# A change to a kernel

A Trainium2 kernel in raw Bass. Each change is traced through the code before it is run; then its result is given, and at the end why.

## The inputs

From the reference program:

~~~python
D_MODEL = 1024
BATCH = 1
SEQ = 256
DEPTH = 2
HEAD_DIM = 64
ATT_WIDTH = D_MODEL // 2
ATT_HEADS = ATT_WIDTH // HEAD_DIM
SG_WIDTH = D_MODEL // 4
SG_GROUPS = 4
SG_GROUP_DIM = SG_WIDTH // SG_GROUPS
CONV_WIDTH = D_MODEL // 4
MIX_WIDTH = ATT_WIDTH + SG_WIDTH + CONV_WIDTH
Q_OFF = 0
K_OFF = Q_OFF + ATT_WIDTH
V_OFF = K_OFF + ATT_WIDTH
SGU_OFF = V_OFF + ATT_WIDTH
SGV_OFF = SGU_OFF + SG_WIDTH
CA_OFF = SGV_OFF + SG_WIDTH
CG_OFF = CA_OFF + CONV_WIDTH
IN_COLS = CG_OFF + CONV_WIDTH
MOBA_BLOCK = 256
MOBA_TOPK = 3
Q_CHUNK = 128
SG_CHUNK = 128
CONV_TAPS = 31
ROPE_THETA = 10000.0
N_EXPERTS = 16
N_EXPERT_GROUPS = 4
EXPERTS_PER_GROUP = N_EXPERTS // N_EXPERT_GROUPS
TOP_K = 2
D_EXPERT = D_MODEL // 2
LN_EPS = 1e-5
NEG = -1e30
DEEPNORM_ALPHA = (2.0 * DEPTH) ** 0.25
DEEPNORM_BETA = (8.0 * DEPTH) ** -0.25
kernel_name = "hymba_moba_gmlp_conformer_grouped_moe"
_drawn_inputs = setup_inputs
def setup_inputs(seed: int = 0) -> dict:
    key = jax.random.key(seed)
    ks = jax.random.split(key, 24)
    f32 = jnp.float32
    nrm = lambda k, shape, sc: jax.random.normal(k, shape, f32) * sc
    gain = lambda k, shape: 1.0 + 0.02 * jax.random.normal(k, shape, f32)
    return {
        "x": jax.random.normal(ks[0], (BATCH, SEQ, D_MODEL), f32),
        "ln_in_g": gain(ks[1], (D_MODEL,)),
        "ln_in_b": nrm(ks[2], (D_MODEL,), 0.02),
        "w_in": nrm(ks[3], (DEPTH, D_MODEL, IN_COLS), D_MODEL ** -0.5),
        "w_out": nrm(ks[4], (DEPTH, MIX_WIDTH, D_MODEL), MIX_WIDTH ** -0.5 * DEEPNORM_BETA),
        "sg_ln_g": gain(ks[5], (DEPTH, SG_WIDTH)),
        "sg_ln_b": nrm(ks[6], (DEPTH, SG_WIDTH), 0.02),
        "sg_w": nrm(ks[7], (DEPTH, SG_GROUPS, SG_CHUNK, SG_CHUNK), SG_CHUNK ** -0.5),
        "sg_b": gain(ks[8], (DEPTH, SG_GROUPS, SG_CHUNK)),
        "conv_w": nrm(ks[9], (DEPTH, CONV_TAPS, CONV_WIDTH), CONV_TAPS ** -0.5),
        "conv_b": nrm(ks[10], (DEPTH, CONV_WIDTH), 0.02),
        "conv_ln_g": gain(ks[11], (DEPTH, CONV_WIDTH)),
        "conv_ln_b": nrm(ks[12], (DEPTH, CONV_WIDTH), 0.02),
        "ln_mix_g": gain(ks[13], (DEPTH, D_MODEL)),
        "ln_mix_b": nrm(ks[14], (DEPTH, D_MODEL), 0.02),
        "w_router": nrm(ks[15], (D_MODEL, N_EXPERTS), D_MODEL ** -0.5),
        "router_bias": nrm(ks[16], (N_EXPERTS,), 0.01),
        "w_gate": nrm(ks[17], (DEPTH, N_EXPERTS, D_MODEL, D_EXPERT), D_MODEL ** -0.5),
        "w_up": nrm(ks[18], (DEPTH, N_EXPERTS, D_MODEL, D_EXPERT), D_MODEL ** -0.5),
        "w_down": nrm(ks[19], (DEPTH, N_EXPERTS, D_EXPERT, D_MODEL), D_EXPERT ** -0.5 * DEEPNORM_BETA),
        "ln_ffn_g": gain(ks[20], (DEPTH, D_MODEL)),
        "ln_ffn_b": nrm(ks[21], (DEPTH, D_MODEL), 0.02),
    }
def setup_inputs(seed=0):
    import zlib
    import numpy as np
    out = dict(_drawn_inputs(seed))
    spreads = {}
    factors = {'sg_ln_g': 14.596,
     'sg_ln_b': 17.202,
     'sg_b': 4.627,
     'conv_b': 3.012,
     'conv_ln_g': 4.413,
     'conv_ln_b': 8.0}
    for name, (base, spread) in spreads.items():
        noise = np.random.default_rng([zlib.crc32(name.encode()), seed]).standard_normal(out[name].shape)
        drawn = base * np.exp(spread * noise) if base else spread * noise
        out[name] = __import__('jax').numpy.asarray(drawn.astype(out[name].dtype))
    for name, factor in factors.items():
        out[name] = (out[name] * factor).astype(out[name].dtype)
    return out
~~~

## The kernel

This version passes the check below. Parts that the changes do not touch are left out, as marked.

~~~python
import math
from contextlib import ExitStack
import numpy as np
import concourse.bass as bass
from concourse import mybir
ALU = mybir.AluOpType
ACT = mybir.ActivationFunctionType
AX_X = mybir.AxisListType.X
F32 = mybir.dt.float32
BF16 = mybir.dt.bfloat16
I32 = mybir.dt.int32
F32R = mybir.dt.float32r
P = 128
SEQ = 256
TB = SEQ // P
D = 1024
KC = D // P
DEPTH = 2
HD = 64
# ... lines 20 to 23 left out
CV = 256
CB = CV // P
# ... lines 26 to 30 left out
DE = 512
FC = DE // P
PAIRS = EXPERTS // 2
SLOTS = 64
ROUNDS = SEQ // SLOTS
EPS = 1e-5
NEG = -1e30
ALPHA = (2.0 * DEPTH) ** 0.25
# ... lines 39 to 48 stand in the diff
TURNS = GROUP * PAIR_UNITS // RING
ITERS = PAIRS // GROUP
assert GROUP * PAIR_UNITS % RING == 0
# ... lines 52 to 55 left out
OUT_CHUNKS = [4, 5, 6, 7, 0, 1, 2, 3]
SPLITS = 4
LN_TILES = 4 * TB
COL_NORMS = 2 * DEPTH
def constants():
    t = np.zeros((P, T_COLS), np.float32)
    half = HD // 2
    inv = (10000.0 ** (-np.arange(half, dtype=np.float64) / half)).astype(np.float32)
    ang = np.arange(SEQ, dtype=np.float32)[:, None] * inv[None, :]
    for b in range(TB):
        t[:, T_COS + b * half:T_COS + (b + 1) * half] = np.cos(ang[b * P:(b + 1) * P].astype(np.float64))
        t[:, T_SIN + b * half:T_SIN + (b + 1) * half] = np.sin(ang[b * P:(b + 1) * P].astype(np.float64))
    t[:, T_IOTA:T_IOTA + SLOTS] = 1 + np.arange(SLOTS)
# ... lines 69 to 75 left out
def trunk(nc, x, ln_in_g, ln_in_b, w_in, w_out, sg_ln_g, sg_ln_b, sg_w, sg_b, conv_w, conv_b,
          conv_ln_g, conv_ln_b, ln_mix_g, ln_mix_b, w_router, router_bias, w_gate, w_up, w_down,
          ln_ffn_g, ln_ffn_b, table, out):
    with ExitStack() as ctx:
        def sb(name, shape, dt=F32):
            return ctx.enter_context(nc.sbuf_tensor(name, [P] + shape, dt))
        def sem(name):
            return ctx.enter_context(nc.semaphore(name))
        bank = [ctx.enter_context(nc.psum_tensor(f"bank{i}", [P, BANK], F32)) for i in range(8)]
        ring = sb("ring", [RING, UNIT])
# ... lines 86 to 91 left out
        xT = xT_area[:, :].rearrange("p (c t) -> p c t", c=KC)
# ... lines 93 to 106 left out
        cv_ln = sb("cv_ln", [DEPTH, 2, CV])
# ... lines 108 to 148 left out
        hidT = area_b[:, 1536:2048].rearrange("p (c s) -> p c s", c=FC)
# ... lines 150 to 159 left out
        w_split = [nc.alloc_sbuf_tensor_at(f"w_split{i}", [P, 2, BANK], F32R,
                                           offset=area_a_at + i * 4096 if i < 3 else area_b_at + 8192)
                   for i in range(SPLITS)]
        xe = nc.alloc_sbuf_tensor_at("xe", [P, KC, GROUP * P], F32, offset=xT_at)
        pick = nc.alloc_sbuf_tensor_at("pick", [P, TB, GROUP * P], F32R, offset=area_a_at + 8192)
# ... lines 165 to 170 left out
        iota = tab[:, T_IOTA:T_IOTA + SLOTS]
# ... lines 172 to 180 left out
        landed = [sem(f"landed{i}") for i in range(RING)]
        first_half_in = sem("first_half_in")
        used = sem("used")
# ... lines 184 to 209 left out
        v0_pe = sem("v0_pe")
# ... lines 211 to 225 left out
        w_lo_ready = sem("w_lo_ready")
# ... lines 227 to 241 left out
        class Pass:
            def __init__(self, name, used_sem, landed_sems, unit0, used0, pair0, rounds):
                self.unit0 = unit0
                self.load0 = unit0 if rounds == 1 and name == "main" else 0
# ... lines 246 to 251 stand in the diff
        def moe_sems(name):
            return {k: sem(f"{name}_{k}") for k in (
                "pick", "pick_w", "gathered", "xe", "pick_t", "back", "slot_gate", "silu", "hid", "hid_t", "hidT",
                "down_half", "y_hi", "y_lo", "comb", "added", "stats", "renumber")}
        main_sems = moe_sems("moe")
        passes = []
        for l in range(DEPTH):
# ... lines 259 to 265 stand in the diff
        def unit_at(n):
            return ring[:, n % RING, :]
        def wait_unit(pe, n):
            pe.wait_ge(landed[n % RING], 16 * (n // RING + 1))
# ... lines 270 to 273 left out
        def _(sp):
            for b in range(TB):
                sp.dma_start(h[:, b, :], x[0, b * P:(b + 1) * P, :]).then_inc(x_in[b], 16)
            sp.dma_start(tab[:, :], table[:, 0:T_BEFORE]).then_inc(table_in, 16)
            for i, (src_in, src_mix, src_ffn) in enumerate(((ln_in_g, ln_mix_g, ln_ffn_g), (ln_in_b, ln_mix_b, ln_ffn_b))):
                sp.dma_start(col_par[:, 0, i, :], src_in.rearrange("(p c) -> p c", c=KC)).then_inc(col_par_in, 16)
                sp.dma_start(col_par[:, 1::2, i, :], src_mix.rearrange("l (p c) -> p l c", c=KC)).then_inc(col_par_in, 16)
                sp.dma_start(col_par[:, 2::2, i, :], src_ffn[0:DEPTH - 1].rearrange("l (p c) -> p l c", c=KC))\
                  .then_inc(col_par_in, 16)
            def load_setup():
                sp.dma_start(ln_par[:, 0, :], bcast_row(ln_in_g, D)).then_inc(par_in, 16)
                sp.dma_start(ln_par[:, 1, :], bcast_row(ln_in_b, D)).then_inc(par_in, 16)
                sp.dma_start(taps_rows[0:DEPTH * TAPS, :], conv_w.rearrange("l k c -> (l k) c")).then_inc(setup_in, 16)
                sp.dma_start(taps_rows[DEPTH * TAPS:, :], conv_b).then_inc(setup_in, 16)
                sp.dma_start(sgb_rows, sg_b.rearrange("l g t -> (l g) t")).then_inc(setup_in, 16)
                sp.dma_start(sgw_rows, sg_w.rearrange("l g t s -> t (l g) s")).then_inc(setup_in, 16)
            def load_small():
                sp.dma_start(orders, table[:, T_BEFORE:T_COLS]).then_inc(small_in, 16)
                sp.wait_ge(pool_const, 4)
                sp.dma_start(w_rt[:, :, 0:EXPERTS], w_router.rearrange("(p c) n -> p c n", c=KC)).then_inc(small_in, 16)
                sp.dma_start(r_bias[:, :], bcast_row(router_bias, EXPERTS)).then_inc(small_in, 16)
                for dst, g, s in ((sg_ln, sg_ln_g, sg_ln_b), (cv_ln, conv_ln_g, conv_ln_b)):
                    for i, src in enumerate((g, s)):
                        sp.dma_start(dst[:, :, i, :],
# ... lines 298 to 315 stand in the diff
                    for u in range(PAIR_UNITS):
# ... lines 317 to 335 stand in the diff
                        load_small()
                load_pairs(l, main, PAIRS, 0, 0)
                sp.wait_ge(routed, l + 1)
                n = sp.value_load(fullest[0:1, l:l + 1], min_val=0, max_val=SEQ)
                with sp.If(n > SLOTS):
                    sp.wait_ge(used, (l + 1) * LAYER_UNITS)
                    sp.sem_inc(more.used, RING)
                    with sp.Fori(0, ROUNDS - 1) as rnd:
                        with sp.Fori(0, ITERS) as it:
                            load_pairs(l, more, GROUP, rnd, it)
                    sp.wait_ge(more.used, RING + (ROUNDS - 1) * PAIRS * PAIR_UNITS)
            for b in range(TB):
                sp.wait_ge(result_ready, b + 1)
                sp.dma_start(out[0, b * P:(b + 1) * P, :], h[:, b, :]).then_inc(out_done, 16)
            sp.wait_ge(out_done, 16 * TB)
        @block.tensor
        def _(pe):
# ... lines 353 to 365 left out
            def keep_clock(at, n):
                for _ in range(n):
                    pe.matmul(bank[at][:, :], ones_bf[:, :], ones_bf[:, :].unsqueeze(1).to_broadcast([P, 4, P]),
                              start=True, stop=True)
            def turn(src, b):
                for half in range(2):
                    dst = bank[2 * b + half]
                    for c in range(4):
                        mm = pe.transpose(dst[:, c * P:(c + 1) * P], src[:, b, 4 * half + c::KC], ident)
# ... lines 375 to 380 left out
                                       start=c < 4, stop=c >= 4)
                mm.then_inc(shift_pe, 1)
            def wait_xT(l, stage, b):
# ... lines 384 to 394 stand in the diff
            def product(l, i, b):
                n, k0 = i // KC, i % KC
                if k0 % 4 == 0:
                    pe.wait_ge(x_lo_ready, 2 * TB * l + TB * (k0 // 4) + b + 1)
                pe.wait_ge(w_lo_ready, 2 * KC * l + i + 1)
                w = w_split[i % SPLITS]
# ... lines 401 to 407 stand in the diff
                return mm
            def rows_slab(n, banks):
                for b in range(TB):
                    block_slab(n, b, bank[banks[b]])
            def experts(l, ps, pairs, rnd, it):
                s = ps.s
                pairs_before = rnd * PAIRS + it * GROUP
                groups_before = rnd * ITERS + it
                def nth(name, j, k=1, per=1):
                    pe.wait_ge(s[name], pairs_before * per + ((ps.pair0 + j) * per + k))
                def nth_group(name, g, k, per):
# ... lines 419 to 426 stand in the diff
                        if c >= 2:
                            nth_group("xe", g, c - 1, KC)
                        elif c == 0 and g:
                            nth("back", GROUP * g - 1)
                            nth("slot_gate", GROUP * g - 1)
                        for b in range(TB):
                            if c == 0:
                                nth_group("pick", g, b + 1, TB)
                            for part in (n_hi, n_lo):
                                mm = pe.matmul(bank[c % 2][:, :], part[:, b, c::KC], pick[:, b, :],
                                               start=b == 0 and part is n_hi, stop=b == TB - 1 and part is n_lo)
                        mm.then_inc(s["gathered"], 1)
                def turn_pick(j):
                    nth("pick_w", j)
                    for b in range(TB):
                        mm = pe.transpose(bank[j % 2][:, b * P:(b + 1) * P], pick_w[:, b, :], ident)
# ... lines 443 to 458 stand in the diff
                def turn_hid(j):
                    nth("hid", j)
                    for c in range(FC):
                        mm = pe.transpose(bank[2][:, c * P:(c + 1) * P], hid[:, c::FC], ident)
# ... lines 463 to 481 stand in the diff
                        if k == 0:
                            nth("back", j)
                        if b == 0:
# ... lines 485 to 487 left out
                        elif j:
                            nth("added", j - 1, k + 3, 4)
                        for part in (y_hi, y_lo):
                            mm = pe.matmul(bank[(7, 4)[k % 2]][:, :], back[:, b, :], part[:, n * BANK:(n + 1) * BANK],
                                           start=part is y_hi, stop=part is y_lo)
                        mm.then_inc(s["comb"], 1)
                gather(0, range(0, 4))
                for j in range(pairs):
# ... lines 496 to 505 left out
                    if (j + 1) % GROUP == 0 and j + 1 < pairs:
                        gather((j + 1) // GROUP, range(0, 4))
# ... lines 508 to 511 left out
            for l in range(DEPTH):
                u0 = l * LAYER_UNITS
                for b in range(TB):
# ... lines 515 to 543 stand in the diff
                        for hp in range(HEADS // 2):
                            mm = pe.transpose(bank[2 * i + b][:, hp * P:(hp + 1) * P],
# ... lines 546 to 552 stand in the diff
                for par in range(2):
                    pe.matmul(bank[6 + par][:, :], ident_bf[:, :],
                              mask_bf[:, P:2 * P].unsqueeze(1).to_broadcast([P, 4, P]), start=True, stop=False,
# ... lines 556 to 578 left out
                for b in range(TB):
                    pe.wait_ge(sgv_ready, TB * l + b + 1)
                    for g in range(GROUPS):
# ... lines 582 to 588 stand in the diff
                        src = prob0[:, 4 * g + i, :] if g < 2 else prob1[:, 2 * g - 4 + i // 2, (i % 2) * P:(i % 2 + 1) * P]
                        mm = pe.transpose(bank[(g + 6) % 8][:, i * P:(i + 1) * P], src, ident)
                    mm.then_inc(probT_pe, 1)
# ... lines 592 to 617 left out
                for c in range(2 * KC - SPLITS):
                    for b in range(TB):
                        product(l, c, b)
                for b in range(TB):
                    for c in range(2 * KC - SPLITS, 2 * KC):
# ... lines 623 to 627 left out
                for b in range(TB):
                    pe.wait_ge(norm_ready, 2 * TB * l + TB + b + 1)
                    turn(normal, b)
                    if b == 0 and l == 0:
                        shift_strips()
                    elif b == 0:
                        keep_clock(5, KEEP_MIX)
                    wait_xT(l, 2, b)
                    for c in range(KC):
                        q = c % 4 * STRIP
                        mm = pe.matmul(bank[4 + 2 * b][q:q + STRIP, 0:P], w_rt_gain[:, l, c, :],
                                       xT[:, c, b * P:(b + 1) * P], start=c < 4, stop=c >= 4)
# ... lines 640 to 657 left out
                main, more = passes[l]
                pe.wait_ge(n_hi_ready, TB * (l + 1))
                pe.wait_ge(n_lo_ready, TB * (l + 1))
                experts(l, main, PAIRS, 0, 0)
                with pe.If(n > SLOTS):
                    with pe.Fori(0, ROUNDS - 1) as rnd:
                        with pe.Fori(0, ITERS) as it:
                            experts(l, more, GROUP, rnd, it)
        @block.scalar
        def _(act):
# ... lines 668 to 671 left out
            def scaled_columns(stage, norm, parts):
                for b, half in parts:
                    act.wait_ge(tr_pe, 4 * stage + 2 * b + half + 1)
                    for i in range(4):
                        c = 4 * half + i
                        ins = act.activation(xT[:, c, b * P:(b + 1) * P], bank[2 * b + half][:, i * P:(i + 1) * P],
                                             ACT.Identity, scale=col_par[:, norm, 0, c:c + 1],
# ... lines 679 to 691 stand in the diff
                act.activation(xT[:, 0:4, b * P:(b + 1) * P], bank[2 * b][:, :].rearrange("p (c t) -> p c t", c=4),
                               ACT.Copy).then_inc(tr_act, 1)
            def strips_out(l, b):
# ... lines 695 to 697 left out
            def x_high(l):
                for half in range(2):
                    for b in range(TB):
                        act.wait_ge(tr_pe, 4 * (3 * l + 1) + TB * half + b + 1)
                        act.activation(x_hi[:, 4 * half:4 * half + 4, b * P:(b + 1) * P],
                                       bank[(5 + 2 * b, b)[half]][:, :].rearrange("p (c t) -> p c t", c=4), ACT.Copy)\
                           .then_inc(x_hi_ready, 1)
            def normal_high(l, b):
                act.wait_ge(norm_ready, 2 * TB * l + TB + b + 1)
                act.activation(n_hi[:, b, :], normal[:, b, :], ACT.Copy).then_inc(n_hi_ready, 1)
            def experts(l, ps, pairs, rnd, it):
                s = ps.s
                pairs_before = rnd * PAIRS + it * GROUP
                groups_before = rnd * ITERS + it
                units_before = pairs_before * PAIR_UNITS
                def nth(name, j, k=1, per=1):
                    act.wait_ge(s[name], pairs_before * per + ((ps.pair0 + j) * per + k))
                def tokens(g):
                    for c in range(KC):
                        act.wait_ge(s["gathered"], groups_before * KC + ((ps.pair0 // GROUP + g) * KC + c + 1))
                        act.activation(xe[:, c, :], bank[c % 2][:, :], ACT.Identity,
                                       scale=col_par[:, 2 * l + 1, 0, c:c + 1], bias=col_par[:, 2 * l + 1, 1, c:c + 1])\
                           .then_inc(s["xe"], 1)
# ... lines 721 to 727 stand in the diff
                       .then_inc(s["slot_gate"], 1)
                    nth("slot_gate", j)
                    if ps.main and j == 0:
                        next_params(ln_ffn_g[l], ln_ffn_b[l], 2 * TB * (l + 1))
                    for n in range(2):
                        if n == 0:
                            nth("down_half", j)
                        else:
                            act.wait_ge(ps.used, units_before + (ps.used0 + PAIR_UNITS * (j + 1)))
                        act.activation(y_hi[:, n * BANK:(n + 1) * BANK], bank[5 + n][:, :], ACT.Copy,
                                       scale=slot_gate[:, j % 2:j % 2 + 1]).then_inc(s["y_hi"], 1)
            act.preload_act_table(ACT.Identity)
# ... lines 740 to 752 stand in the diff
                    act.wait_ge(qkT_pe, 4 * l + 2 * b + 1)
                    act.activation(qkT[:, 0, :, b * P:(b + 1) * P],
                                   bank[b][:, :].rearrange("p (c t) -> p c t", c=4), ACT.Copy).then_inc(qkT_act, 1)
                act.wait_ge(v0_pe, l + 1)
                act.activation(v_rows[:, 0, :], bank[4][:, :], ACT.Copy).then_inc(v_ready, 1)
                for qb in range(TB):
                    act.wait_ge(max_ready, TB * l + qb + 1)
                    for hd in range(HEADS):
                        if qb == 0:
                            src, dst = bank[6 + hd % 2][:, (hd // 2) * P:(hd // 2 + 1) * P], prob0[:, hd, :]
                        else:
                            src = bank[2 * (hd // 4) + hd % 2][:, (hd // 2 % 2) * SEQ:(hd // 2 % 2 + 1) * SEQ]
# ... lines 765 to 771 stand in the diff
                    act.activation(probT[:, g, :], bank[(g + 6) % 8][:, :], ACT.Copy).then_inc(probT_act, 1)
                act.wait_ge(probT_pe, 6 * (l + 1))
                for i in range(SPLITS - 1):
# ... lines 775 to 777 left out
                for i in range(SPLITS - 1, 2 * KC):
# ... lines 779 to 781 left out
                if l == 0:
                    act.wait_ge(shift_pe, 1)
                    act.activation(shift_logits[:, :], bank[5][:, 0:DEPTH], ACT.Copy).then_inc(shift_copied, 1)
# ... lines 785 to 792 left out
                main, more = passes[l]
                experts(l, main, PAIRS, 0, 0)
                act.wait_ge(routed, l + 1)
                n = act.value_load(fullest[0:1, l:l + 1], min_val=0, max_val=SEQ)
                with act.If(n > SLOTS):
                    with act.Fori(0, ROUNDS - 1) as rnd:
                        with act.Fori(0, ITERS) as it:
                            experts(l, more, GROUP, rnd, it)
        @block.gpsimd
        def _(pool):
# ... lines 803 to 820 left out
            def gain_and_shift(b, first):
                pool.wait_ge(norm_ready, first + b + 1)
                pool.wait_ge(par_in, 32 * (first // TB + 1))
# ... lines 824 to 827 left out
            def rotate(l, i):
                for b in range(TB):
# ... lines 830 to 833 left out
                    pool.tensor_tensor(o[:, :, 0, :], a[:, :, 0, :], s[:, :, 1, :], ALU.subtract)
                    pool.tensor_tensor(o[:, :, 1, :], a[:, :, 1, :], s[:, :, 0, :], ALU.add).then_inc(rot_done, 1)
            for l in range(DEPTH):
# ... lines 837 to 851 left out
                pool.wait_ge(main_sems["pick"], TB * (ITERS * l + 1))
# ... lines 853 to 859 left out
        def _(dve):
# ... lines 861 to 866 left out
            def norm_stats(src, b, width):
                parts = max(1, width // BANK)
                w = width // parts
                for k in range(parts):
                    ins = dve.bn_stats(stats[:, b, k, :], src[:, k * w:(k + 1) * w])
# ... lines 872 to 879 left out
            def norm_apply(i, src, dst, b, gain, shift, signal):
                step(dve.scalar_tensor_tensor(out=dst, in0=src, scalar=mv[:, b, 0:1], in1=gain,
                                              op0=ALU.subtract, op1=ALU.mult))
                dve.wait_ge(ln_rstd, i + 1)
                dve.scalar_tensor_tensor(out=dst, in0=dst, scalar=rstd[:, i:i + 1], in1=shift,
                                         op0=ALU.mult, op1=ALU.add).then_inc(signal, 1)
            def norm_center(i, src, b):
                dve.wait_ge(ln_rstd, i + 1)
                dve.tensor_scalar(normal[:, b, :], src, mv[:, b, 0:1], rstd[:, i:i + 1], ALU.subtract, ALU.mult)\
                   .then_inc(norm_ready, 1)
            def layer_norms(src, dst, gain, shift, width, signal):
                i = [norm_stats(src(b), b, width) for b in range(TB)]
                for b in range(TB):
                    norm_apply(i[b], src(b), dst(b), b, gain, shift, signal)
            def half_turned(l, b):
                dve.wait_ge(tr_pe, 4 * (3 * l + 2) + 2 * b + 2)
                dve.tensor_copy(xT[:, 4:8, b * P:(b + 1) * P], bank[2 * b + 1][:, :].rearrange("p (c t) -> p c t", c=4))\
                   .then_inc(tr_dve, 1)
            def scaled_columns(stage, norm):
                for b in range(TB):
                    dve.wait_ge(tr_pe, 4 * stage + 2 * b + 2)
                    for c in range(4):
                        ins = dve.tensor_scalar(xT[:, 4 + c, b * P:(b + 1) * P], bank[2 * b + 1][:, c * P:(c + 1) * P],
                                                col_par[:, norm, 0, 4 + c:5 + c], col_par[:, norm, 1, 4 + c:5 + c],
                                                ALU.mult, ALU.add)
                    ins.then_inc(tr_dve, 1)
# ... lines 906 to 913 stand in the diff
                    for b in range(TB):
                        dve.wait_ge(x_hi_ready, 2 * TB * l + TB * half + b + 1)
                        dve.tensor_tensor(x_lo[:, 4 * half:4 * half + 4, b * P:(b + 1) * P],
                                          bank[(5 + 2 * b, b)[half]][:, :].rearrange("p (c t) -> p c t", c=4),
                                          x_hi[:, 4 * half:4 * half + 4, b * P:(b + 1) * P].bitcast(F32), ALU.subtract)\
# ... lines 919 to 925 left out
            def residual(l, b, n):
                half = h[:, b, n * BANK:(n + 1) * BANK]
                step(dve.scalar_tensor_tensor(out=half, in0=half, scalar=ALPHA, in1=bank[4 + 2 * b + n][:, :],
                                              op0=ALU.mult, op1=ALU.add))
                return dve.bn_stats(stats[:, b, n, :], half)
            def rotary_products(l, i):
                for b in range(TB):
                    src = bank[2 * i + b][:, :].rearrange("p (h d) -> p h d", d=HD // 2)
                    if i == 1:
                        dve.wait_ge(rot_done, 2 * TB * l + b + 1)
                    for t0, dst in ((T_COS, by_cos[b]), (T_SIN, by_sin[b])):
                        angle = tab[:, t0 + b * 32:t0 + (b + 1) * 32].unsqueeze(1).to_broadcast([P, 16, 32])
                        ins = dve.tensor_tensor(dst.rearrange("p (h d) -> p h d", d=HD // 2), src, angle, ALU.mult)
                    ins.then_inc(rot_products, 1)
            def routing(l):
# ... lines 941 to 950 left out
                def ranks(v, n, m, dst):
# ... lines 952 to 959 left out
                    step(dve.tensor_reduce(dst, c0, AX_X, ALU.add))
# ... lines 961 to 981 left out
            def normal_low(l, b):
                dve.wait_ge(n_hi_ready, TB * l + b + 1)
                dve.tensor_tensor(n_lo[:, b, :], normal[:, b, :], n_hi[:, b, :].bitcast(F32), ALU.subtract)\
                   .then_inc(n_lo_ready, 1)
            def experts(l, ps, pairs, rnd, it):
                s = ps.s
                pairs_before = rnd * PAIRS + it * GROUP
                groups_before = rnd * ITERS + it
                units_before = pairs_before * PAIR_UNITS
                def nth(name, j, k=1, per=1):
                    dve.wait_ge(s[name], pairs_before * per + ((ps.pair0 + j) * per + k))
                def picks(g):
                    if ps.rounds > 1:
                        dve.wait_ge(s["renumber"], rnd + 1)
                    for b in range(TB):
                        nums = slot[:, b, bass.ds(it * (2 * GROUP) + 2 * GROUP * g, 2 * GROUP)]
                        dve.tensor_tensor(pick[:, b, :].rearrange("p (e s) -> p e s", s=SLOTS),
                                          iota.unsqueeze(1).to_broadcast([P, 2 * GROUP, SLOTS]),
                                          nums.unsqueeze(2).to_broadcast([P, 2 * GROUP, SLOTS]), ALU.is_equal)\
                           .then_inc(s["pick"], 1)
                def weighted_picks(j):
                    g, at = j // GROUP, (j % GROUP) * P
                    dve.wait_ge(s["pick"], groups_before * TB + ((ps.pair0 // GROUP + g) * TB + TB))
                    wts = gate[:, :, bass.ds(it * (2 * GROUP) + 2 * j, 2)]
                    dve.tensor_tensor(pick_w.rearrange("p b (e s) -> p b e s", e=2),
                                      pick[:, :, at:at + P].bitcast(F32).rearrange("p b (e s) -> p b e s", e=2),
                                      wts.unsqueeze(3).to_broadcast([P, TB, 2, SLOTS]), ALU.mult).then_inc(s["pick_w"], 1)
                def add_back(j, parts):
                    for k in parts:
                        n, b = k // 2, k % 2
                        nth("comb", j, k + 1, 4)
                        a = acc[:, b, n * BANK:(n + 1) * BANK]
                        dve.tensor_tensor(a, a, bank[(7, 4)[k % 2]][:, :], ALU.add).then_inc(s["added"], 1)
                def sum_stats(j, parts):
                    for k in parts:
                        n, b = k // 2, k % 2
                        nth("added", j, k + 1, 4)
                        dve.bn_stats(stats[:, b, n, :], acc[:, b, n * BANK:(n + 1) * BANK]).then_inc(s["stats"], 1)
                picks(0)
# ... lines 1021 to 1027 stand in the diff
                    if j:
                        add_back(j - 1, (0, 1))
                    nth("hid_t", j)
                    dve.tensor_copy(hidT, bank[2][:, :].rearrange("p (c s) -> p c s", c=FC)).then_inc(s["hidT"], 1)
# ... lines 1032 to 1036 left out
                    if j + 1 < pairs:
                        if (j + 1) % GROUP == 0:
                            picks((j + 1) // GROUP)
                        weighted_picks(j + 1)
                    for n in range(2):
                        nth("y_hi", j, n + 1, 2)
                        half = slice(n * BANK, (n + 1) * BANK)
                        dve.scalar_tensor_tensor(out=y_lo[:, half], in0=bank[5 + n][:, :],
                                                 scalar=slot_gate[:, j % 2:j % 2 + 1], in1=y_hi[:, half].bitcast(F32),
                                                 op0=ALU.mult, op1=ALU.subtract).then_inc(s["y_lo"], 1)
# ... lines 1047 to 1049 left out
                dve.wait_ge(s["stats"], 4 * (rnd * ITERS + it + (l + 1 if ps.main else 1)))
# ... lines 1051 to 1057 left out
            for l in range(DEPTH):
# ... lines 1059 to 1074 left out
                for k in range(TAPS):
                    for cb in range(CB):
                        n = CB * k + cb
                        tap = tapsT[:, cb, l * TAPS + k:l * TAPS + k + 1]
                        src = glu[:, cb, k:k + SEQ]
                        if k == 0:
                            ins = dve.tensor_scalar(conv[:, cb, :], src, tap,
                                                    tapsT[:, cb, DEPTH * TAPS + l:DEPTH * TAPS + l + 1], ALU.mult, ALU.add)
                        else:
                            dve.wait_ge(conv_step, CB * TAPS * l + n - 1)
                            ins = dve.scalar_tensor_tensor(out=conv[:, cb, :], in0=src, scalar=tap,
                                                           in1=conv[:, cb, :], op0=ALU.mult, op1=ALU.add)
                        ins.then_inc(conv_step, 1)
                if l == 0:
                    dve.wait_ge(small_in, 16 * 7)
                    dve.tensor_copy(before_bf[:, :], orders[:, 0:P]).then_inc(casts, 1)
# ... lines 1091 to 1099 stand in the diff
                            cv_ln[:, l, 0, :], cv_ln[:, l, 1, :], CV, conv_ln_done)
                for b in range(TB):
                    dve.wait_ge(qkT_pe, 4 * l + 2 * b + 2)
# ... lines 1103 to 1107 left out
                for qb in range(TB):
                    for i in range((2, 4)[qb]):
                        dve.wait_ge(scores_pe, 6 * l + 2 * qb + i + 1)
                        if qb == 0:
                            src = bank[6 + i][:, :].rearrange("p (h k) -> p h k", h=4)
                            dst = row_max[:, 0, i::2]
                        else:
                            src = bank[i][:, :].rearrange("p (h k) -> p h k", h=2)
                            dst = row_max[:, 1, 4 * (i // 2) + i % 2:4 * (i // 2) + i % 2 + 3:2]
                        ins = dve.tensor_reduce(dst, src, AX_X, ALU.max)
# ... lines 1118 to 1134 left out
                for i in range(SPLITS - 1):
                    w_low(l, i)
                x_low(l)
                for i in range(SPLITS - 1, 2 * KC):
# ... lines 1139 to 1157 left out
                main, more = passes[l]
                experts(l, main, PAIRS, 0, 0)
                with dve.If(n > SLOTS):
                    with dve.Fori(0, ROUNDS - 1) as rnd:
                        dve.tensor_scalar(slot[:, :, :], slot[:, :, :], -float(SLOTS), None, ALU.add)\
                           .then_inc(more.s["renumber"], 1)
                        with dve.Fori(0, ITERS) as it:
                            experts(l, more, GROUP, rnd, it)
# ... lines 1166 to 1174 left out
_ORDER = ["x", "ln_in_g", "ln_in_b", "w_in", "w_out", "sg_ln_g", "sg_ln_b", "sg_w", "sg_b", "conv_w", "conv_b",
          "conv_ln_g", "conv_ln_b", "ln_mix_g", "ln_mix_b", "w_router", "router_bias", "w_gate", "w_up", "w_down",
# ... lines 1177 to 1192 left out
~~~

## The check

Each version is built for the chip and then run in the instruction-level simulator with its race detector on. The run must end, and the outputs must be finite and agree with the reference within bounds. A version can fail by a data race, a semaphore race, a deadlock, NaN or inf, wrong values, a read of memory that it has not written, or a refusal by the build. The simulator fills memory that was never written with NaN and refuses most reads of bytes that still belong to an earlier tile.

## Change 1, to the kernel above

~~~diff
--- before.py
+++ after.py
@@ -39,10 +39,10 @@
 SCALE = HD ** -0.5
 BANK = 512
 STRIP = 32
-UNIT = 4096
-RING = 8
-SLABS = 5 + 2
-PAIR_UNITS = 6
+UNIT = 2048
+RING = 16
+SLABS = 2 * (5 + 2)
+PAIR_UNITS = 12
 LAYER_UNITS = SLABS + PAIR_UNITS * PAIRS
 SLAB_COLS = [2048, 0, 512, 1536, 1024]
 GROUP = 4
@@ -246,6 +246,7 @@
                 self.used0 = used0
                 self.pair0 = pair0
                 self.main = name == "main"
+                self.landing = 16 if self.main else 32
                 self.rounds = rounds
                 self.used = used_sem
                 self.landed = landed_sems
@@ -259,7 +260,8 @@
             m = Pass("main", used, landed, l * LAYER_UNITS + SLABS, l * LAYER_UNITS + SLABS, l * PAIRS, 1)
             m.s = main_sems
             more_used = sem(f"more{l}_used")
-            more_landed = [sem(f"more{l}_landed{i}") for i in range(RING)]
+            more_both = [sem(f"more{l}_landed{i}") for i in range(RING // 2)]
+            more_landed = [more_both[i // 2] for i in range(RING)]
             o = Pass("more", more_used, more_landed, l * LAYER_UNITS + SLABS, RING, 0, ROUNDS - 1)
             o.s = moe_sems(f"more{l}")
             passes.append((m, o))
@@ -298,18 +300,22 @@
                                      src.rearrange("(a l) n -> a l n", a=1).to_broadcast([P, DEPTH, SG]))\
                           .then_inc(small_in, 16)
             def load_slab(l, i, n):
-                if n >= RING:
-                    sp.wait_ge(used, n - RING + 1)
-                dst = unit_at(n).rearrange("p (c n) -> p c n", c=KC)
                 if i < 5:
                     src = w_in[l].rearrange("(p c) n -> p c n", c=KC)[:, :, SLAB_COLS[i]:SLAB_COLS[i] + BANK]
                 else:
                     src = w_out[l].rearrange("(c p) n -> p c n", p=P)[:, :, (i - 5) * BANK:(i - 4) * BANK]
+                to = [unit_at(n + k).rearrange("p (c n) -> p c n", c=KC // 2) for k in range(2)]
+                of = [src[:, KC // 2 * k:KC // 2 * (k + 1), :] for k in range(2)]
                 if n == 0:
-                    sp.dma_start(dst[:, :, CV:], src[:, :, CV:]).then_inc(first_half_in, 16)
-                    sp.dma_start(dst[:, :, 0:CV], src[:, :, 0:CV]).then_inc(landed[0], 16)
-                else:
-                    sp.dma_start(dst, src).then_inc(landed[n % RING], 16)
+                    for k in range(2):
+                        sp.dma_start(to[k][:, :, CV:], of[k][:, :, CV:]).then_inc(first_half_in, 16)
+                    for k in range(2):
+                        sp.dma_start(to[k][:, :, 0:CV], of[k][:, :, 0:CV]).then_inc(landed[k], 16)
+                    return
+                for k in (0, 1) if i < 5 else (1, 0):
+                    if n >= RING:
+                        sp.wait_ge(used, n - RING + 2)
+                    sp.dma_start(to[k], of[k]).then_inc(landed[(n + k) % RING], 16)
             def load_pairs(l, ps, pairs, rnd, it):
                 for j in range(pairs):
                     first = it * (2 * GROUP) + 2 * j
@@ -317,19 +323,19 @@
                         k = PAIR_UNITS * j + u
                         turn = rnd * (ITERS * GROUP * PAIR_UNITS) + it * (GROUP * PAIR_UNITS)
                         sp.wait_ge(ps.used, turn + (ps.used0 + k - RING + 1))
-                        half = u // 2 if u < 4 else u - 4
-                        if u < 4:
-                            w = (w_gate, w_up)[u % 2][l].rearrange("e (p c) n -> p e (c n)", c=KC)
+                        part = 2 * (u // 4) + u % 2 if u < 8 else u - 8
+                        if u < 8:
+                            w = (w_gate, w_up)[u // 2 % 2][l].rearrange("e (p c) n -> p e (c n)", c=KC)
                         else:
                             w = w_down[l].rearrange("e (p c) n -> p e (c n)", c=FC)
-                        src = w[:, bass.ds(first, 2), half * 2048:(half + 1) * 2048]
+                        src = w[:, bass.ds(first, 2), part * 1024:(part + 1) * 1024]
                         at = (ps.unit0 + k) % RING
                         sp.dma_start(ring[:, at, :].rearrange("p (e n) -> p e n", e=2), src)\
                           .then_inc(ps.landed[at], 16)
             for l in range(DEPTH):
                 main, more = passes[l]
                 for i in range(SLABS):
-                    load_slab(l, i, l * LAYER_UNITS + i)
+                    load_slab(l, i, l * LAYER_UNITS + 2 * i)
                     if l == 0 and i == 0:
                         load_setup()
                     if l == 0 and i == 1:
@@ -384,11 +390,14 @@
                 pe.wait_ge(tr_act, TR_ACT * l + TB * (stage // 2) + b + 1)
                 pe.wait_ge(tr_dve, TR_DVE * l + TB * (stage // 2) + b + 1)
             def block_slab(n, b, dst):
-                wait_unit(pe, n)
-                w = unit_at(n).rearrange("p (c n) -> p c n", c=KC)
                 for c in range(KC):
-                    mm = pe.matmul(dst[:, :], xT[:, c, b * P:(b + 1) * P], w[:, c, :],
+                    u = n + c // 4
+                    if c % 4 == 0:
+                        wait_unit(pe, u)
+                    mm = pe.matmul(dst[:, :], xT[:, c, b * P:(b + 1) * P], unit_at(u)[:, c % 4 * BANK:(c % 4 + 1) * BANK],
                                    start=c == 0, stop=c == KC - 1)
+                    if b == TB - 1 and c == 3:
+                        mm.then_inc(used, 1)
                 if b == TB - 1:
                     mm.then_inc(used, 1)
                 return mm
@@ -401,7 +410,7 @@
                 for k, (x, part) in enumerate(((x_hi, 0), (x_hi, 1), (x_lo, 0))):
                     mm = pe.matmul(bank[4 + 2 * b + n][:, :], x[:, k0, b * P:(b + 1) * P], w[:, part, :],
                                    start=k0 == 0 and k == 0, stop=k0 == KC - 1 and k == 2)
-                    if k0 == KC - 1 and b == 0 and k == 0:
+                    if k0 == KC - 1 and b == 0 and k < 2:
                         mm.then_inc(used, 1)
                 if b == TB - 1:
                     mm.then_inc(chunk_used, 1)
@@ -419,8 +428,8 @@
                     pe.wait_ge(s[name], groups_before * per + ((ps.pair0 // GROUP + g) * per + k))
                 def landed_unit(k):
                     at = (ps.unit0 + k) % RING
-                    turns = rnd * (ITERS * TURNS * 16) + it * (TURNS * 16)
-                    pe.wait_ge(ps.landed[at], turns + 16 * ((ps.load0 + k) // RING + 1))
+                    turns = rnd * (ITERS * TURNS * ps.landing) + it * (TURNS * ps.landing)
+                    pe.wait_ge(ps.landed[at], turns + ps.landing * ((ps.load0 + k) // RING + 1))
                     return ring[:, at, :]
                 def gather(g, chunks):
                     for c in chunks:
@@ -443,16 +452,16 @@
                     mm.then_inc(s["pick_t"], 1)
                 def gate_up(j):
                     g, at = j // GROUP, (j % GROUP) * P
-                    for u in range(4):
-                        if j % GROUP == 0 and u == 2:
+                    for u in range(8):
+                        if j % GROUP == 0 and u == 4:
                             gather(g, range(4, KC))
-                        w = landed_unit(PAIR_UNITS * j + u).rearrange("p (e c n) -> p e c n", e=2, c=4)
-                        for c in range(4):
-                            k = 4 * (u // 2) + c
-                            if j % GROUP == 0 and u % 2 == 0:
+                        w = landed_unit(PAIR_UNITS * j + u).rearrange("p (e c n) -> p e c n", e=2, c=2)
+                        for c in range(2):
+                            k = 4 * (u // 4) + 2 * (u % 2) + c
+                            if j % GROUP == 0 and u // 2 % 2 == 0:
                                 nth_group("xe", g, k + 1, KC)
                             for e in range(2):
-                                mm = pe.matmul(bank[2 + u % 2][e * SLOTS:(e + 1) * SLOTS, :],
+                                mm = pe.matmul(bank[2 + u // 2 % 2][e * SLOTS:(e + 1) * SLOTS, :],
                                                xe[:, k, at + e * SLOTS:at + (e + 1) * SLOTS], w[:, e, c, :],
                                                start=k == 0, stop=k == KC - 1)
                         mm.then_inc(ps.used, 1)
@@ -463,19 +472,22 @@
                     mm.then_inc(s["hid_t"], 1)
                 def down(j):
                     nth("hidT", j)
-                    for u in range(2):
-                        w = landed_unit(PAIR_UNITS * j + 4 + u).rearrange("p (e c n) -> p e c n", e=2, c=2)
+                    for u in range(0, FC, 2):
+                        w = [landed_unit(PAIR_UNITS * j + 8 + u).rearrange("p (e n) -> p e n", e=2), None]
                         for n in range(2):
                             for c in range(2):
+                                k = u + c
+                                if n == 0 and c == 1:
+                                    w[1] = landed_unit(PAIR_UNITS * j + 8 + k).rearrange("p (e n) -> p e n", e=2)
                                 for e in range(2):
-                                    k = 2 * u + c
                                     mm = pe.matmul(bank[5 + n][e * SLOTS:(e + 1) * SLOTS, :],
                                                    hidT[:, k, e * SLOTS:(e + 1) * SLOTS],
-                                                   w[:, e, c, n * BANK:(n + 1) * BANK],
+                                                   w[c][:, e, n * BANK:(n + 1) * BANK],
                                                    start=k == 0, stop=k == FC - 1)
-                            if u == 1 and n == 0:
+                                if n == 1:
+                                    mm.then_inc(ps.used, 1)
+                            if u == FC - 2 and n == 0:
                                 mm.then_inc(s["down_half"], 1)
-                        mm.then_inc(ps.used, 1)
                 def combine(j, parts):
                     for k in parts:
                         n, b = k // 2, k % 2
@@ -515,29 +527,31 @@
                     pe.wait_ge(norm_ready, 2 * TB * l + b + 1)
                     turn(normal, b)
                 wait_xT(l, 0, TB - 1)
-                w = unit_at(u0).rearrange("p (c n) -> p c n", c=KC)
                 for k in (2, 3, 0, 1):
                     if l == 0 and k == 2:
-                        pe.wait_ge(first_half_in, 16)
-                    elif k == (2, 0)[l == 0]:
-                        wait_unit(pe, u0)
+                        pe.wait_ge(first_half_in, 32)
                     for c in range(KC):
+                        if k == (2, 0)[l == 0] and c % 4 == 0:
+                            wait_unit(pe, u0 + c // 4)
                         mm = pe.matmul(bank[4 + k // 2][:, (k % 2) * SEQ:(k % 2 + 1) * SEQ],
-                                       w[:, c, k * P:(k + 1) * P], xT[:, c, :], start=c == 0, stop=c == KC - 1)
+                                       unit_at(u0 + c // 4)[:, c % 4 * BANK + k * P:c % 4 * BANK + (k + 1) * P], xT[:, c, :],
+                                       start=c == 0, stop=c == KC - 1)
+                        if k == 1 and c == 3:
+                            mm.then_inc(used, 1)
                 mm.then_inc(used, 1)
                 if l == 0:
                     setup()
-                rows_slab(u0 + 1, (0, 1))
+                rows_slab(u0 + 2, (0, 1))
                 if l == 0:
                     pe.wait_ge(setup_copied, 1)
-                rows_slab(u0 + 2, (2, 3))
+                rows_slab(u0 + 4, (2, 3))
                 pe.wait_ge(conv_step, CB * TAPS * (l + 1))
                 for b in range(TB):
                     for cb in range(CB):
                         mm = pe.transpose(bank[4][:, b * CV + cb * P:b * CV + (cb + 1) * P],
                                           conv[:, cb, b * P:(b + 1) * P], ident)
                 mm.then_inc(convT_pe, 1)
-                rows_slab(u0 + 3, (6, 7))
+                rows_slab(u0 + 6, (6, 7))
                 pe.wait_ge(rot_done, 2 * TB * (l + 1))
                 for b in range(TB):
                     for i in range(2):
@@ -546,7 +560,7 @@
                                               qk_rows[:, b, i * ATT + hp * P:i * ATT + (hp + 1) * P], ident)
                         mm.then_inc(qkT_pe, 1)
                 pe.wait_ge(conv_ln_done, TB * (l + 1))
-                block_slab(u0 + 4, 0, bank[4]).then_inc(v0_pe, 1)
+                block_slab(u0 + 8, 0, bank[4]).then_inc(v0_pe, 1)
                 pe.wait_ge(gelu_ready, TB * (l + 1))
                 pe.wait_ge(qkT_act, 2 * l + 1)
                 pe.wait_ge(qkT_dve, 2 * l + 1)
@@ -582,7 +596,7 @@
                         mm = pe.matmul(bank[4][:, b * SG + g * HD:b * SG + (g + 1) * HD], sgwT[:, l, g, :],
                                        uv[:, b, SG + g * HD:SG + (g + 1) * HD], start=True, stop=True)
                 mm.then_inc(spatial_pe, 1)
-                block_slab(u0 + 4, 1, bank[5])
+                block_slab(u0 + 8, 1, bank[5])
                 for g in range(6):
                     pe.wait_ge(prob_ready, 3 * l + g // 2 + 1)
                     for i in range(4):
@@ -679,13 +693,13 @@
                                              bias=col_par[:, norm, 1, c:c + 1])
                     ins.then_inc(tr_act, 1)
             def w_high(l, i):
-                n = l * LAYER_UNITS + 5 + i // KC
-                if i % KC == 0:
+                c = OUT_CHUNKS[i % KC]
+                n = l * LAYER_UNITS + 10 + 2 * (i // KC) + c // 4
+                if i % 4 == 0:
                     act.wait_ge(landed[n % RING], 16 * (n // RING + 1))
                 if i >= SPLITS:
                     act.wait_ge(chunk_used, 2 * KC * l + i - SPLITS + 1)
-                c = OUT_CHUNKS[i % KC]
-                act.activation(w_split[i % SPLITS][:, 0, :], unit_at(n)[:, c * BANK:(c + 1) * BANK], ACT.Copy)\
+                act.activation(w_split[i % SPLITS][:, 0, :], unit_at(n)[:, c % 4 * BANK:(c % 4 + 1) * BANK], ACT.Copy)\
                    .then_inc(w_hi_ready, 1)
             def half_turned(l, b):
                 act.wait_ge(tr_pe, 4 * (3 * l + 2) + 2 * b + 1)
@@ -721,7 +735,7 @@
                 for j in range(pairs):
                     if j % GROUP == 0:
                         tokens(j // GROUP)
-                    act.wait_ge(ps.used, units_before + (ps.used0 + PAIR_UNITS * j + 3))
+                    act.wait_ge(ps.used, units_before + (ps.used0 + PAIR_UNITS * j + 6))
                     act.activation(silu, bank[2][:, :], ACT.Silu).then_inc(s["silu"], 1)
                     nth("pick_t", j)
                     act.activation(unread, bank[j % 2][:, 0:SEQ], ACT.Copy, accum_out=slot_gate[:, j % 2:j % 2 + 1])\
@@ -740,13 +754,13 @@
             act.wait_ge(col_par_in, 16 * 6)
             for l in range(DEPTH):
                 scaled_columns(3 * l, 2 * l, [(0, 0), (1, 0)])
-                act.wait_ge(used, l * LAYER_UNITS + 1)
+                act.wait_ge(used, l * LAYER_UNITS + 2)
                 act.activation(conv_sig, bank[5][:, :].rearrange("p (c t) -> p c t", c=CB), ACT.Sigmoid)\
                    .then_inc(sig_ready, 1)
                 next_params(ln_mix_g[l], ln_mix_b[l], 2 * TB * l + TB)
                 act.wait_ge(conv_ln_done, TB * (l + 1))
                 act.activation(mix[:, :, ATT + SG:D], mix[:, :, ATT + SG:D], ACT.Silu).then_inc(conv_out, 1)
-                act.wait_ge(used, l * LAYER_UNITS + 4)
+                act.wait_ge(used, l * LAYER_UNITS + 8)
                 for b in range(TB):
                     act.activation(uv[:, b, :], bank[6 + b][:, :], ACT.Gelu_apprx_tanh).then_inc(gelu_ready, 1)
                 for b in range(TB):
@@ -765,7 +779,7 @@
                             dst = prob1[:, hd, :]
                         act.activation(dst, src, ACT.Exp, bias=neg_max[:, qb, hd:hd + 1], scale=SCALE,
                                        accum_out=row_sum[:, qb, hd:hd + 1]).then_inc(exp_done, 1)
-                act.wait_ge(used, l * LAYER_UNITS + 5)
+                act.wait_ge(used, l * LAYER_UNITS + 10)
                 act.activation(v_rows[:, 1, :], bank[5][:, :], ACT.Copy).then_inc(v_ready, 1)
                 for g in (1, 3, 5):
                     act.wait_ge(probT_pe, 6 * l + g + 1)
@@ -906,8 +920,8 @@
             def w_low(l, i):
                 dve.wait_ge(w_hi_ready, 2 * KC * l + i + 1)
                 w, c = w_split[i % SPLITS], OUT_CHUNKS[i % KC]
-                dve.tensor_tensor(w[:, 1, :], unit_at(l * LAYER_UNITS + 5 + i // KC)[:, c * BANK:(c + 1) * BANK],
-                                  w[:, 0, :].bitcast(F32), ALU.subtract).then_inc(w_lo_ready, 1)
+                unit = unit_at(l * LAYER_UNITS + 10 + 2 * (i // KC) + c // 4)
+                dve.tensor_tensor(w[:, 1, :], unit[:, c % 4 * BANK:(c % 4 + 1) * BANK], w[:, 0, :].bitcast(F32), ALU.subtract).then_inc(w_lo_ready, 1)
             def x_low(l):
                 for half in range(2):
                     dve.wait_ge(tr_pe, 4 * (3 * l + 1) + 3 + half)
@@ -1021,7 +1035,7 @@
                 weighted_picks(0)
                 for j in range(pairs):
                     nth("silu", j)
-                    dve.wait_ge(ps.used, units_before + (ps.used0 + PAIR_UNITS * j + 4))
+                    dve.wait_ge(ps.used, units_before + (ps.used0 + PAIR_UNITS * j + 8))
                     dve.tensor_tensor(hid, silu, bank[3][:, :], ALU.mult).then_inc(s["hid"], 1)
                     if ps.main and j == 1:
                         dve.wait_ge(acc_init, TB * (l + 1))
@@ -1091,9 +1105,9 @@
                     dve.tensor_copy(ident_bf[:, :], ident).then_inc(casts, 1)
                     dve.tensor_copy(mask_bf[:, :], orders[:, P:3 * P]).then_inc(casts, 1)
                     dve.wait_ge(casts, 3)
-                dve.wait_ge(used, l * LAYER_UNITS + 2)
+                dve.wait_ge(used, l * LAYER_UNITS + 4)
                 rotary_products(l, 0)
-                dve.wait_ge(used, l * LAYER_UNITS + 3)
+                dve.wait_ge(used, l * LAYER_UNITS + 6)
                 rotary_products(l, 1)
                 dve.wait_ge(convT_pe, l + 1)
                 layer_norms(lambda b: bank[4][:, b * CV:(b + 1) * CV], lambda b: mix[:, b, ATT + SG:D],
~~~

### Trace

1. The hunks in order.
- Constants: UNIT 4096 to 2048, RING 8 to 16, SLABS 7 to 14, PAIR_UNITS 6 to 12. This touches `ring`, `landed` and every `used` count.
- Pass: `landing` is 16 for main, 32 for more.
- Semaphores of more: slots 2i and 2i+1 share `more_both[i]`.
- `load_slab`: two DMAs per slab, four for the first slab of layer 0, and for output slabs unit 1 goes first.
- `load_pairs`: eight gate/up units and four down units per pair.
- `block_slab`, the first slab and `product`: `used` rises twice per slab.
- `landed_unit`, `gate_up`, `down`: new counts and views.
- `w_high`, `w_low`: unit picked by `c // 4`.
- ACT and DVE waits on `used` become 2, 8, 10, +6 and +8, 4, 6.

2. Space and divisibility. The ring was 8*4096 fp32 and is now 16*2048, the same 131072 bytes per partition. GROUP * PAIR_UNITS = 48 and 48 % 16 = 0, so the assert holds and TURNS = 3 as before. LAYER_UNITS = 14 + 96 = 110. `landed` grows by eight semaphores; more keeps eight per layer. The Trainium skill's overview gives 256 semaphores per core; some of them are reserved. The full list is partly left out, so the total cannot be formed; the visible groups (54 in `moe_sems`, 16 landed, 18 for more) stay below that.

3. First slab, l=0. Columns 256..511 of both units add to `first_half_in`, 32 in all, and PE waits 32 before k=2. Columns 0..255 add to landed[0] and landed[1]; PE waits for them at k=0, c=0 and c=4. At l=1 the wait comes at k=2, on units 110 and 111. Is the release too early? k runs 2, 3, 0, 1, so k=1, c=3 is the last read of unit 0 and the final matmul the last of unit 1. The tensor engine page says matmuls complete in program order, so `used` reaches 1 and then 2 only after those reads.

4. Row slabs. `rows_slab(u0 + 2)` runs b=0 with no increment, then b=1 adds at c=3 and c=7: used is 4. The slab at u0+4 gives 6, u0+6 gives 8, and u0+8 with b=1 gives 10. DVE waits 4 and 6 for `rotary_products`, ACT waits 2 for bank 5, 8 for the gelu and 10 for bank 5 again. Each is the second increment of its slab, so the whole accumulation is finished. The b=0 call on u0+8 attaches only `v0_pe`.

5. Output slabs. The units are 10, 11 for n=0 and 12, 13 for n=1. `w_high` i=0 has c=4, so n=11, and it waits; i=4 has c=0, so n=10, and it waits; i=8 gives 13 and i=12 gives 12. Chunks between share the same unit. `w_low` picks the same unit behind `w_hi_ready`. Release: `product` with i=7, b=0 waits `w_lo_ready` of 8, which follows all eight high and low reads, then k=0 and k=1 each add one: used 12. For i=15, used 14. Freeing both units at once is sound.

6. Reuse of slots by slabs. At l=1, n=110, both DMAs wait `used` >= 110-16+2 = 96, which covers units 94 and 95, the previous owners of slots 14 and 15. The reversed order k=1, 0 of an output slab uses the same covering value. In layer 0 slab units stop at 13, so no slab reuses a slot. `wait_unit` needs 16*(n//16+1): slot 14 has units 14, 30, ..., 94, 110, and 110//16+1 = 7 loads. Correct.

7. Main pairs. `used0` is 14 at l=0. For k=2 the wait is 14+2-16+1 = 1, which frees slot 0 of unit 0. For k=95 it is 94, covering unit 93, and unit 109 sits in slot 13, as 93 did. For k=0, however, the value is 14+0-16+1 = -1; the passing code had 7+0-8+1 = 0. Does that block? A counter at or above zero satisfies >= -1, and slot 14 is fresh. The arithmetic is harmless; whether the builder accepts a negative immediate is not stated by the Trainium skill, and it stays a residual risk. k=1 gives 0.

8. Gate and up. For u=0..7 the DMA takes weight `u // 2 % 2` and part 2*(u//4)+u%2: gate 0,1, up 0,1, gate 2,3, up 2,3. A part has 1024 columns, two c rows of 512, for each of two experts: 2048 floats, a full unit. PE has k = 4*(u//4)+2*(u%2)+c = 2*part+c, and bank 2 or 3 by `u // 2 % 2`. Last trip u=7, c=1: k=7, `stop`. Bank 2 ends after u=5, so `used` +6 for the silu is right; bank 3 ends after u=7, +8. `gather(g, range(4, KC))` comes at u=4, before k=4 is needed, and the `xe` waits run on u=0, 1, 4, 5 for k=0..7.

9. Down. Units 8..11 carry c=0..3 with 1024 columns per expert. For u=0, w[0] is unit 8 and w[1] unit 9, waited at n=0, c=1 before its first read. Increments occur at n=1 after c=0 and c=1, each the last read of its unit. For u=2, units 10 and 11 follow. `down_half` rises after n=0, c=1, k=3, with bank 5 closed. ACT's wait for bank 6 is `used0 + 12*(j+1)`, the last increment of the pair. The `start` matmuls of e=0 and e=1 write partitions 0..63 and 64..127, different quadrants, so the PSUM page's zero regions do not clear each other.

10. Shared semaphores of more. The DMA page warns that two DMAs in flight on one semaphore can fill each other's count. unit0 is 14 or 124, both even, so k and k+1 form a pair on one semaphore: in layer 0, k=0 in slot 14, k=1 in slot 15. PE waits 32 even for k=0, the full sum of both. Can a next-turn increment stand in? k=16 waits `more.used` >= 17, which needs PE past its wait of 32, so both had landed. Afterwards the count can be 48 when PE waits 32 for k=1, and that data had landed already. At k=16 PE needs 64, the sum of all four DMAs. No substitution is possible.

11. Does waiting on both deadlock? The load of k=17 needs `more.used` 18, the use of k=1, which PE does before it waits for k=16. SP can therefore issue both. Per iteration each pair semaphore gains 3*32 = 96, which is TURNS*landing; per round 192. Last trip, rnd=2, it=1, k=47: 2*192 + 96 + 32*3 = 576 = 18*32. SP's closing wait is 16+3*96 = 304, met by 288 uses plus the initial 16.

12. Left out: aliases in lines 86 to 91 and other waits on `used`, if any. Nothing printed places setup rows in the ring. The changed slices keep dtype, partition start and engine.

13. Weighing. No printed count, slot or bank comes out wrong. The riskiest new access is a read of a more slot under a shared semaphore, closed by `ps.landing * ((ps.load0 + k) // RING + 1)` together with the `used` wait before each reload. The remaining doubts are the -1 wait at build time and, less so, the strictness of the detector about the shared semaphore. The forecast is a pass.

Verdict before the run: it passes the check (chance of passing: 77 in 100).

### Result

The version was refused by the build.

~~~text
IndexError: slice (Some(1024), Some(1536), None) for dimension 2 is out of range [0, 1024] for [128, 8, 1024]
  line 1204, in kernel: trunk(nc, *args)
  line 275, in trunk: @block.sync
  line 338, in _: load_slab(l, i, l * LAYER_UNITS + 2 * i)
  line 306, in load_slab: src = w_out[l].rearrange("(c p) n -> p c n", p=P)[:, :, (i - 5) * BANK:(i - 4) * BANK]
~~~

## Trying a fix

The build refused the slice 1024:1536 in dimension 2 of the [128, 8, 1024] view of `w_out[l]`. In `load_slab` the slice is `(i - 5) * BANK:(i - 4) * BANK`; with BANK = 512 those numbers mean i = 7. Slabs 0 to 4 come from `w_in` and slabs 5 and 6 cover all 1024 columns of `w_out`, so i = 7 does not exist. The change set `SLABS = 2 * (5 + 2)`, which now counts units, but left `for i in range(SLABS):` in the sync block, which counts weight slabs. It already steps units with `2 * i` and issues two DMAs per call. The loop must make seven calls, giving units 0 to 13. The other printed uses, `LAYER_UNITS` and the `Pass` arguments, need the unit count 14, so halving SLABS itself would break them; only the loop is mended.

~~~diff
--- before.py
+++ after.py
@@ -335,5 +335,5 @@
             for l in range(DEPTH):
                 main, more = passes[l]
-                for i in range(SLABS):
+                for i in range(SLABS // 2):
                     load_slab(l, i, l * LAYER_UNITS + 2 * i)
                     if l == 0 and i == 0:
~~~

Seven calls load units 0 to 13 of each layer, the last slice being 512:1024, and `load_pairs` then begins at unit 14 as `unit0` says. The refusal hid everything built after it. The main doubt is the wait for k = 0 in layer 0, whose value is 14 - 16 + 1 = -1; the builder or simulator may refuse it. Left-out uses of `used` or `SLABS` are a smaller doubt. The printed counts for slots and the shared semaphores agree, so a pass is more likely. Chance of passing: 72 in 100.

The patched version was refused by the build.

~~~text
ValueError: I-105: sem-ge-imm wait on semaphore #125 (used) compares with -1, which the hardware reads as unsigned 4294967295. A wait value must be between 0 and 2147483647.
  line 1205, in kernel: r = run_bass_kernel_spmd(nc, [arrays], core_ids=[0])
~~~

### A second try, on top of the first

The slice refusal is gone, so the first patch cured its fault; the message now shows a second one that the refusal hid, and which step 7 had left open as a residual risk. The builder rejects a wait on `used` for -1, which the hardware would read as 4294967295. In `load_pairs` the main pass of layer 0 has `turn` = 0 and `used0` = 14, so k = 0 waits for 14 + 0 - 16 + 1 = -1. Before the change it was 7 + 0 - 8 + 1 = 0. RING = 16 with SLABS = 14 set it off: units 14 and 15 now go to slots that no unit has held. A repair can wait only where the slot had an owner, which `load_slab` already does by `if n >= RING:`. The same guard on `ps.used0 + k` fits here. The other printed waits on `used` stay positive.

~~~diff
--- before.py
+++ after.py
@@ -323,5 +323,6 @@
                         k = PAIR_UNITS * j + u
                         turn = rnd * (ITERS * GROUP * PAIR_UNITS) + it * (GROUP * PAIR_UNITS)
-                        sp.wait_ge(ps.used, turn + (ps.used0 + k - RING + 1))
+                        if ps.used0 + k >= RING:
+                            sp.wait_ge(ps.used, turn + (ps.used0 + k - RING + 1))
                         part = 2 * (u // 4) + u % 2 if u < 8 else u - 8
                         if u < 8:
~~~

Only k = 0 and k = 1 of layer 0 lose their wait, of -1 and 0, and they fill the fresh slots 14 and 15. From k = 2 the wait is 1 or more. The rest of the main pass keeps its waits, and `more` starts from `used0` = RING, so its register waits stay. No ordering is lost. What remains is whatever the two refusals hid: a left-out count on `used`, or the shared semaphores under the detector. Chance of passing: 84 in 100.

The patched version passed the check.

The pass confirms both edits together: seven slab calls per layer, and no wait on `used` before a first fill. The pass came from the simulator; the patched version was not run on a chip. The first try's "issues two DMAs per call" does not hold for the first call of layer 0, which issues four because it splits each of its two units by columns; every other call issues two. The patch cures both faults and adds no order. It gives up no part of the change: the waits dropped, for -1 at k = 0 and for 0 at k = 1 in layer 0, guarded slots without an earlier owner.

## Why change 1 failed

The rule for the first fault comes from the message: a slice must stay inside its dimension. Before the change `SLABS` was 7 and counted slabs and ring units alike, so one constant served both the loop and `LAYER_UNITS`.

The rule for the second fault also comes from a message: a wait value must lie between 0 and 2147483647, because the hardware reads the immediate as unsigned. With 7 slab units before a ring of 8, the first pair unit filled the last fresh slot and its wait came to exactly 0. With 14 before a ring of 16, two fresh slots are left, and the same formula falls one below zero for the first of them.

On a chip. The build refuses this version, so no program exists and nothing reaches a chip.

The trace in hindsight. No step visited the bound of the slab loop. Step 1 records `load_slab` as "two DMAs per slab" and never sets `for i in range(SLABS):`, an unchanged line beside a changed one, against the doubled constant. Step 6 then states "In layer 0 slab units stop at 13", which is false for this version: unit 13 belongs to i = 6, and the loop goes on to i = 7 with n = 14. Step 2 used `SLABS` as 14 for `LAYER_UNITS`, while the number of slabs was assumed to be seven. Step 13's "No printed count, slot or bank comes out wrong" is false for the same reason. One last trip by hand, i = 13, gives columns 4096:4608 of a 1024-wide tensor.

Step 7 rightly computed -1 for k = 0 and kept the builder's view of it as a risk, but its "The arithmetic is harmless" is false. It compared the counter with a signed -1, while the wait's field is unsigned; the run after the first patch was refused for it. The patched version no longer issues that wait. The unit, landing and `used` counts of steps 3 to 5 and 8 to 11 recount correctly for seven slabs.

To carry over. When a constant is doubled because its unit changes, as from slabs to half-slab ring units, list every use of it, unchanged loop bounds included, and run each loop's last trip against the tensor's shape. Run the first trip too: a wait value that falls below zero is a fault, not a wait that is always met.
